# A change to a kernel

A Trainium2 kernel in Tile. Each change is traced through the code before it is run; then its result is given, and at the end why.

## The inputs

From the reference program:

~~~python
D_MODEL = 1024
BATCH = 1
SEQ = 2048
DEPTH = 1
GRID_W = 64
CTX_LEN = 256
D_MIX = D_MODEL
F_WIDTH = D_MIX // 4
N_FGROUPS = 4
FGROUP_DIM = F_WIDTH // N_FGROUPS
SSD_WIDTH = D_MIX - F_WIDTH
SSD_HEAD_DIM = 64
SSD_HEADS = SSD_WIDTH // SSD_HEAD_DIM
SSD_GROUPS = 4
HEADS_PER_GROUP = SSD_HEADS // SSD_GROUPS
D_STATE = 128
BC_WIDTH = SSD_GROUPS * D_STATE
CONV_DIM = SSD_WIDTH + 2 * BC_WIDTH
D_CONV = 7
CHUNK = 128
XBC_OFF = F_WIDTH + SSD_WIDTH
IN_WIDTH = XBC_OFF + CONV_DIM + 2 * SSD_HEADS
D_FF = -(-8 * D_MODEL // (3 * 256)) * 256
N_MOD = 6
EPS = 1e-6
kernel_name = 'fourier_ssd_hybrid_prefix_block'
_drawn_inputs = setup_inputs
def setup_inputs(seed: int = 0) -> dict:
    key = jax.random.key(seed)
    ks = jax.random.split(key, 24)
    nrm = lambda k, shape, fan_in: jax.random.normal(k, shape, jnp.float32) * fan_in ** -0.5
    gain = lambda k, n: 1.0 + 0.05 * jax.random.normal(k, (DEPTH, n), jnp.float32)
    dt0 = jnp.exp(jax.random.uniform(ks[10], (DEPTH, 2, SSD_HEADS), jnp.float32)
                  * (math.log(0.1) - math.log(0.001)) + math.log(0.001))
    return {
        'x': jax.random.normal(ks[0], (BATCH, SEQ, D_MODEL), jnp.float32),
        'c': jax.random.normal(ks[1], (BATCH, D_MODEL), jnp.float32),
        'ctx': jax.random.normal(ks[2], (BATCH, CTX_LEN, D_MODEL), jnp.float32),
        'c_ctx': jax.random.normal(ks[3], (D_MODEL,), jnp.float32),
        'w_ada': nrm(ks[4], (DEPTH, D_MODEL, N_MOD * D_MODEL), D_MODEL),
        'b_ada': 0.01 * jax.random.normal(ks[5], (DEPTH, N_MOD * D_MODEL), jnp.float32),
        'g_pre_mix': gain(ks[6], D_MODEL),
        'g_post_mix': gain(ks[7], D_MODEL),
        'g_pre_ffn': gain(ks[8], D_MODEL),
        'g_post_ffn': gain(ks[9], D_MODEL),
        'w_in': nrm(ks[11], (DEPTH, D_MODEL, IN_WIDTH), D_MODEL),
        'conv_w': nrm(ks[12], (DEPTH, CONV_DIM, D_CONV), D_CONV),
        'conv_b': 0.01 * jax.random.normal(ks[13], (DEPTH, CONV_DIM), jnp.float32),
        'dt_bias': dt0 + jnp.log(-jnp.expm1(-dt0)),
        'a_log': jnp.log(jax.random.uniform(ks[14], (DEPTH, 2, SSD_HEADS), jnp.float32, 1.0, 16.0)),
        'd_skip': 1.0 + 0.1 * jax.random.normal(ks[15], (DEPTH, SSD_HEADS), jnp.float32),
        'g_ssd': gain(ks[16], SSD_WIDTH),
        'w_out': nrm(ks[17], (DEPTH, D_MIX, D_MODEL), D_MIX),
        'w_gate': nrm(ks[18], (DEPTH, D_MODEL, D_FF), D_MODEL),
        'w_up': nrm(ks[19], (DEPTH, D_MODEL, D_FF), D_MODEL),
        'w_down': nrm(ks[20], (DEPTH, D_FF, D_MODEL), D_FF),
    }
def setup_inputs(seed=0):
    import zlib
    import numpy as np
    out = dict(_drawn_inputs(seed))
    spreads = {}
    factors = {'ctx': 5.439, 'c_ctx': 3.494, 'b_ada': 3.351, 'conv_b': 8.0, 'd_skip': 27.769}
    for name, (base, spread) in spreads.items():
        noise = np.random.default_rng([zlib.crc32(name.encode()), seed]).standard_normal(out[name].shape)
        drawn = base * np.exp(spread * noise) if base else spread * noise
        out[name] = __import__('jax').numpy.asarray(drawn.astype(out[name].dtype))
    for name, factor in factors.items():
        out[name] = (out[name] * factor).astype(out[name].dtype)
    return out
~~~

## The kernel

This version passes the check below. Parts that the changes do not touch are left out, as marked.

~~~python
# ... lines 1 to 5 stand in the diff
from concourse import mybir
from concourse._compat import with_exitstack
F32 = mybir.dt.float32
F32R = mybir.dt.float32r
BF16 = mybir.dt.bfloat16
I32 = mybir.dt.int32
AF = mybir.ActivationFunctionType
ALU = mybir.AluOpType
PSUM = bass.MemoryType.PSUM
DRAM = bass.MemoryType.DRAM
P = 128
D = 1024
KD = D // P
SEQ = 2048
CTX = 256
NCH = SEQ // P
HALF = 1024
ROW = 64
UF0, Z0, X0, B0, C0, DT0 = 0, 256, 1024, 1792, 2304, 2816
XB, BB, CB, ZB = 6, 4, 4, 6
NH = 12
HD = 64
NG = 4
HPG = 3
GW = HPG * HD
# ... lines 31 to 43 stand in the diff
    dft1 = np.zeros((2, HD, 2, 2, HD))
    f = np.arange(HD)
    ang = 2 * np.pi * ((f[:, None] * f[None, :]) % HD) / HD
    s = 1.0 / math.sqrt(SEQ * HD)
    for g in range(2):
# ... lines 49 to 55 stand in the diff
    l1 = np.arange(P)[None, None, None, :]
    a2 = 2 * np.pi * ((n1 * (16 * l1 + p + 4 * q)) % SEQ) / SEQ
    k_f = np.stack([np.cos(a2), np.sin(a2)], axis=3).astype(np.float32)
    return {"k_c": np.ascontiguousarray(k_c), "k_f": np.ascontiguousarray(k_f)}
@with_exitstack
def fourier_ssd_block(ctx, tc, a, dbg=None):
    nc = tc.nc
    V, S, G, T = nc.vector, nc.scalar, nc.gpsimd, nc.tensor
    dma = nc.sync.dma_start
    put = nc.scalar.dma_start
    stop_after = (dbg or {}).get("stop")
    x_d = a["x"].rearrange("b t d -> (b t) d")
# ... lines 68 to 70 left out
    w_out = a["w_out"].rearrange("l d c -> (l d) c")
# ... lines 72 to 75 left out
    cp = ctx.enter_context(tc.tile_pool(name="cp", bufs=1))
    dp = ctx.enter_context(tc.tile_pool(name="dp", bufs=1, space=DRAM))
    pm = ctx.enter_context(tc.tile_pool(name="pm", bufs=2, space=PSUM))
    ap = ctx.enter_context(tc.tile_pool(name="ap", bufs=2))
    wp = ctx.enter_context(tc.tile_pool(name="wp", bufs=2))
    gs = ExitStack()
    g_ = gs.enter_context(tc.tile_pool(name="g", bufs=2))
    px = gs.enter_context(tc.tile_pool(name="px", bufs=2, space=PSUM))
    def mm():
        return pm.tile([P, 2, 512], F32, tag="mm", name="mm")
    def pair():
        return px.tile([P, 2, 512], F32, tag="y", name="y", bufs=1)
    def bank():
        return px.tile([P, 512], F32, tag="a", name="a")
    def act(slot, dt=F32R, shape=(P, KD, 512)):
        return ap.tile(list(shape), dt, tag=slot, name="act" + slot)
    def scratch(name, shape):
        return dp.tile(shape, F32, tag=name, name=name)
    def wsplit(src, shape):
        raw = wp.tile(shape, F32, tag="raw", name="raw", bufs=4)
        dma(raw, src)
        hi = wp.tile(shape, F32R, tag="hi", name="hi")
        S.copy(hi, raw)
# ... lines 99 to 128 stand in the diff
        n = len(src)
        ssq = pool.tile([P, 4], F32, tag="ssq", name="ssq")
        xt = []
        for t in range(n):
            xx = pool.tile([P, D], F32, tag=tags[t], name="xt", bufs=4 if tags[t] == "xt" else 2)
            dma(xx, src[t])
            xt.append(xx)
        for t in range(n):
            jk = pool.tile([P, D], BF16, tag="v", name="junk")
            S.activation(jk, xt[t], AF.Square, accum_out=ssq[:, t : t + 1])
        rstd = rsqrt_cols(pool, ssq[:, 0:n], n, 1.0 / D)
        for t in range(n):
            V.tensor_scalar(xt[t], xt[t], rstd[:, t : t + 1], None, ALU.mult)
        return xt
    def modulate_split(pool, xt, hi, lo, scol, shcol, psum):
        n = len(xt)
        w = n * P
        for k in range(KD):
            ps = psum()
            for t in range(n):
                T.transpose(ps[:, t * P : (t + 1) * P], xt[t][:, k * P : (k + 1) * P], ident)
            v = pool.tile([P, 512], F32, tag="v", name="v")
            S.activation(v[:, 0:w], ps[:, 0:w], AF.Identity, bias=shcol[:, k : k + 1], scale=scol[:, k : k + 1])
            V.tensor_copy(hi[:, k, 0:w], v[:, 0:w])
            V.tensor_tensor(lo[:, k, 0:w], v[:, 0:w], hi[:, k, 0:w].bitcast(F32), op=ALU.subtract)
    def section_rows(sec, i=0):
        base = 0 if sec == 2 else sec * HALF + i * 512
        src = ctx_d if sec == 2 else x_d
# ... lines 157 to 161 left out
    pt = bank()
# ... lines 163 to 171 left out
    pt = bank()
# ... lines 173 to 175 left out
    gpre, gssd, convb, bcol = vcol[:, 0:8], vcol[:, 8:14], vcol[:, 14:28], vcol[:, 28:44]
# ... lines 177 to 182 left out
    dsk = cp.tile([P, NH], F32, name="dsk")
# ... lines 184 to 186 left out
    c4 = g_.tile([P, KD, 4], F32R, tag="lh", name="c4", bufs=1)
# ... lines 188 to 190 left out
    xt0 = None
    for kp in range(KD // 2):
# ... lines 193 to 197 left out
        for kk in range(2):
# ... lines 199 to 213 left out
    pt = bank()
# ... lines 215 to 220 left out
    V.tensor_tensor(mlo, mlo, bcol.unsqueeze(2).to_broadcast([P, 16, 2]), op=ALU.add)
# ... lines 222 to 226 left out
    mods_d = [scratch(f"mod{i}", [1, D]) for i in range(4)]
    def ada_steps():
        for i in range(4):
            acc = g_.tile([P, D], F32, tag="adacc", name="adacc", bufs=1)
            for kb in range(KD):
                wa = wp.tile([P, D], F32, tag="raw", name="adaw", bufs=4)
# ... lines 233 to 239 left out
            br = wp.tile([1, D], F32, tag="raw", name="br", bufs=4)
# ... lines 241 to 246 left out
            if i != 1:
                gr = wp.tile([1, D], F32, tag="raw", name="gr", bufs=4)
                dma(gr, a[{0: "g_post_mix", 2: "g_pre_ffn", 3: "g_post_ffn"}[i]])
                if i == 2:
                    V.scalar_tensor_tensor(br, br, 1.0, gr, ALU.add, ALU.mult)
                else:
                    V.tensor_tensor(br, br, gr, op=ALU.mult)
            dma(mods_d[i], br)
# ... lines 255 to 260 stand in the diff
    xtok_d = [scratch(f"xtok{h}", [8 if h < 2 else 2, P, XB * P]) for h in range(3)]
    btok_d = [scratch(f"btok{h}", [8 if h < 2 else 2, P, BB * P]) for h in range(3)]
    bT_d = [scratch(f"bT{h}", [BB, P, HALF]) for h in range(2)]
    cT_d = [scratch(f"cT{h}", [CB, P, HALF]) for h in range(2)]
    szT_d = [scratch(f"szT{h}", [ZB, P, HALF]) for h in range(2)]
    ufT_d = [[scratch(f"ufT{h}{j}", [P, HALF]) for j in range(2)] for h in range(2)]
    fT_d = [scratch(f"fT{j}", [P, SEQ]) for j in range(2)]
    hin_d = [scratch(f"hin{c}", [P, NH * HD]) for c in range(NCH)]
    def project(w, acts):
        hi, lo = w
        ps = mm()
        for i, (xh, xl, n) in enumerate(acts):
            for k in range(KD):
                for j, (wt, xx) in enumerate(((hi, xh), (hi, xl), (lo, xh))):
                    T.matmul(ps[:, i, 0:n], wt[:, k, :], xx[:, k, 0:n],
                             start=k == 0 and j == 0, stop=k == KD - 1 and j == 2)
        return ps.rearrange("p a b -> p (a b)")
    def dt_section(acts, sec):
        nch = 8 if sec < 2 else 2
        c0 = 8 * sec
        n24 = nch * 24
        raw = g_.tile([P, KD, 24], F32, tag="v", name="dtraw")
        dma(raw, w_in[:, :, DT0 : DT0 + 24])
        w48 = g_.tile([P, KD, 48], F32R, tag="lh", name="w48", bufs=1)
        S.copy(w48[:, :, 0:24], raw)
        V.tensor_tensor(w48[:, :, 24:48], raw, w48[:, :, 0:24].bitcast(F32), op=ALU.subtract)
        ps = pair()
        for i, (xh, xl, n) in enumerate(acts):
# ... lines 289 to 293 left out
        sb = g_.tile([48, HALF], F32, tag="tok", name="dt_sb")
        S.copy(sb[:, 0 : nch * P], ps[0:48].rearrange("p a b -> p (a b)")[:, 0 : nch * P])
        dtp = g_.tile([P, 6, 192], F32, tag="dtp", name="dtp", bufs=1)
# ... lines 297 to 300 left out
        def v3(t):
            return t.rearrange("p (c h) -> p c h", h=24)
        pt = bank()
# ... lines 304 to 307 left out
        S.activation(u, u, AF.Sigmoid, scale=-1.0)
        V.tensor_scalar(z, u, -1.0, 2.0, ALU.mult, ALU.add)
        V.reciprocal(z, z)
        V.tensor_tensor(z, u, z, op=ALU.mult)
        V.tensor_tensor(u, z, z, op=ALU.mult)
# ... lines 313 to 321 left out
        V.tensor_tensor(v3(da), v3(dt), b24(aneg), op=ALU.mult)
        yield
        ps = bank()
# ... lines 325 to 327 left out
        T.matmul(ps[:, n24 : 2 * n24], ones, da, start=True, stop=True)
        ac = q
        V.tensor_copy(ac, ps[:, 0:n24])
        V.tensor_tensor(z, ps[:, n24 : 2 * n24], ac, op=ALU.subtract)
        S.activation(z, z, AF.Exp)
        V.tensor_tensor(scs[:, c0 : c0 + nch, :].rearrange("p c h -> p (c h)"), z, dt, op=ALU.mult)
# ... lines 334 to 339 stand in the diff
            yield
            pt = bank()
            at = g_.tile([96, 2, P], F32, tag="v", name="dt_at")
            for i in range(2):
                T.transpose(pt[0:96, i * P : (i + 1) * P], ac[:, i * 96 : (i + 1) * 96], ident)
            V.tensor_copy(at.rearrange("r i q -> r (i q)"), pt[0:96, 0 : 2 * P])
# ... lines 346 to 349 left out
        acc = g_.tile([P, HALF], F32, tag="acc", name="acc")[:, 0:n]
# ... lines 351 to 363 left out
        st = g_.tile([P, HALF], F32, tag="tok", name="tok")[:, 0:n]
# ... lines 365 to 371 left out
    def column_block(kind, j, sec, ps):
# ... lines 373 to 377 left out
        elif kind == "B":
            acc = conv(ps, n, row, XB + j)
            if sec < 2:
                put(bT_d[sec][j], acc)
            return lambda: to_tokens(acc, n, btok_d[sec], j)
        elif kind == "C":
            put(cT_d[sec][j], conv(ps, n, row, XB + BB + j))
        elif kind == "z":
# ... lines 386 to 391 stand in the diff
            put(ufT_d[sec][j], uf)
    off = {"u": UF0, "z": Z0, "x": X0, "B": B0, "C": C0}
    def hb(t, n=HD):
        return t.unsqueeze(2).to_broadcast([P, t.shape[1], n])
    def heads(t):
        return t.rearrange("p (h e) -> p h e", e=HD)
    def weighted(ci, d, xt):
        xd = g_.tile([P, NH * HD], F32, tag="xd", name="xd", bufs=1)
        G.tensor_tensor(heads(xd), heads(xt), hb(scs[:, ci, d * NH : (d + 1) * NH]), op=ALU.mult)
        return xd
    def chunk_state(ci, d, xd, bt, h_prev, h):
        es = slice(d * NH, (d + 1) * NH)
        if h_prev is not None:
            G.tensor_tensor(heads(h), heads(h_prev), hb(hdec[:, ci, es]), op=ALU.mult)
        for hh in range(2):
            ps = bank()
            for gg in range(2):
                g = 2 * hh + gg
                T.matmul(ps[:, gg * GW : (gg + 1) * GW], bt[:, g * P : (g + 1) * P], xd[:, g * GW : (g + 1) * GW],
                         start=True, stop=True)
            hv = h[:, hh * 2 * GW : (hh + 1) * 2 * GW]
            if h_prev is None:
                V.tensor_copy(hv, ps[:, 0 : 2 * GW])
            else:
                V.tensor_tensor(hv, hv, ps[:, 0 : 2 * GW], op=ALU.add)
        return h
    def new_h():
        return g_.tile([P, NH * HD], F32, tag="h", name="h")
    hstate = {"f": None, "b": None}
    hbfin_d = scratch("hbfin", [P, NH * HD])
    def load_tok(c):
        sec, i = (2, c - NCH) if c >= NCH else divmod(c, 8)
        xt = g_.tile([P, NH * HD], F32, tag="l_x", name="l_x")
        dma(xt, xtok_d[sec][i])
        bt = g_.tile([P, BB * P], F32, tag="l_b", name="l_b")
        dma(bt, btok_d[sec][i])
        return xt, bt
# ... lines 429 to 440 left out
            h = g_.tile([P, NH * HD], F32, tag="dtp", name="hc", bufs=1)
# ... lines 442 to 503 left out
                gg = g_.tile([P, 4, 256], F32, tag="acc", name="gg")
# ... lines 505 to 516 left out
    blocks = light[:2]
# ... lines 518 to 522 left out
    def prep_section(sec, i, slot, xt=None, tags=("xt",) * 4):
        s = 1 if sec == 2 else 0
        if xt is None:
            xt = load_norm(g_, section_rows(sec, i), tags)
        hi, lo = act(slot), act(slot)
        modulate_split(g_, xt, hi, lo, scc[:, s, :], shc[:, s, :], bank)
        return hi, lo, len(xt) * P
    ada = ada_steps()
    fnet = iter(())
    wq = {}
    def want(bi):
        if bi < len(blocks) and bi not in wq and blocks[bi][0] != "dt":
# ... lines 535 to 727 stand in the diff
        src = w_down[2 * fp * P : 2 * (fp + 1) * P, n * 512 : (n + 1) * 512]
        return src.rearrange("(f p) c -> p f c", p=P), [P, 2, 512]
    stream = []
    for _ in order:
        stream += [up_src(i, f) for f in range(NF) for i in range(2)]
        stream += [down_src(n, fp) for n in range(2) for fp in range(NF // 2)]
    ready = {}
    pos = [0]
    def fetch(n):
        for i in range(pos[0], min(pos[0] + n, len(stream))):
            if i not in ready:
                ready[i] = wsplit(*stream[i])
    def next_w():
# ... lines 741 to 746 stand in the diff
        rs = rsqrt_cols(p3, ss, 4, 1.0 / D)
        for t in range(4):
            x2 = p3.tile([P, D], F32, tag="xt", name="fx", bufs=4)
            dma(x2, x2_d[4 * b + t])
            V.scalar_tensor_tensor(os_[t], os_[t], rs[:, t : t + 1], gffn, ALU.mult, ALU.mult)
            V.tensor_tensor(os_[t], os_[t], x2, op=ALU.add)
            dma(out_d[(4 * b + t) * P : (4 * b + t + 1) * P, :], os_[t])
    def finish_last(b, os_, sq, acc):
        x2s = []
        for t in range(4):
            x2 = p3.tile([P, D], F32, tag="xt", name="fx", bufs=4)
            dma(x2, x2_d[4 * b + t])
            x2s.append(x2)
        for t in range(4):
            at = acc[t // 2][:, t % 2, :]
            jk = p3.tile([P, 512], BF16, tag="fjk", name="fjk")
            S.activation(jk, at, AF.Square, accum_out=sq[:, t, 1:2])
            ss = p3.tile([P, 1], F32, tag="fss", name="fss")
            V.tensor_tensor(ss, sq[:, t, 0:1], sq[:, t, 1:2], op=ALU.add)
            rs = rsqrt_cols(p3, ss, 1, 1.0 / D)
            for n, src in ((1, at), (0, os_[t][:, 0:512])):
                ot = os_[t][:, n * 512 : (n + 1) * 512]
# ... lines 769 to 781 stand in the diff
            sg = p3.tile([P, 512], F32, tag="sg", name="sg")
            S.activation(sg, ps[:, 0, :], AF.Silu)
            V.tensor_tensor(sg, ps[:, 1, :], sg, op=ALU.mult)
            th, tl_ = hh[f // 8][:, f % 8, :], hl[f // 8][:, f % 8, :]
            S.copy(th, sg)
            V.tensor_tensor(tl_, sg, th.bitcast(F32), op=ALU.subtract)
# ... lines 788 to 790 left out
        sq = p3.tile([P, 4, 2], F32, tag="fsq", name="fsq")
        res = None
        for n in range(2):
# ... lines 794 to 808 left out
            for t in range(4):
                ot = os_[t][:, n * 512 : (n + 1) * 512]
                V.tensor_copy(ot, acc[t // 2][:, t % 2, :])
                jk = p3.tile([P, 512], BF16, tag="fjk", name="fjk")
                S.activation(jk, ot, AF.Square, accum_out=sq[:, t, n : n + 1])
            if n == 0:
# ... lines 815 to 824 stand in the diff
        "conv_w", "conv_b", "dt_bias", "a_log", "d_skip", "g_ssd", "w_out", "w_gate", "w_up", "w_down"]
def kernel(**inputs):
    import concourse.bacc as _bacc
    from concourse.bass_utils import run_bass_kernel_spmd as _run
    nc = _bacc.Bacc("TRN2", target_bir_lowering=False, num_devices=1, dynamic_dma_scratch_size=1024)
    arrays, args = {}, {}
# ... lines 831 to 840 left out
~~~

## The check

Each version is built for the chip and then run in the instruction-level simulator with its race detector on. The run must end, and the outputs must be finite and agree with the reference within bounds. A version can fail by a data race, a semaphore race, a deadlock, NaN or inf, wrong values, a read of memory that it has not written, or a refusal by the build. The simulator fills memory that was never written with NaN and refuses most reads of bytes that still belong to an earlier tile. Tile gives a tile its slot at its first write; tiles of one tag take their slots in the order in which the code first writes them, while other ready work may be reordered; a deadlock over slots is found when the kernel is built. The race detector takes semaphore waits and drains, with what follows from them, as order. Queue order serves between TensorE's matmuls and transposes, except in the row-tile case below; on another engine it does not order a compute instruction's write after an earlier compute instruction's read, whatever the distance. It also counts as data races, when nothing orders them, two engines on one PSUM bank and 32-partition quadrant, reads included; two matmuls from different row tiles of one tiling mode into one bank and quadrant; and two Pool instructions in which different Q7 cores both read or both write the same 16 partitions, the cores being counted from each operand's start partition. A wait on an engine's compute instruction covers its earlier compute instructions. Most reads of SBUF or PSUM bytes last written under another tensor's name are refused, padding included.

## Change 1, to the kernel above

~~~diff
--- before.py
+++ after.py
@@ -1,5 +1,6 @@
 import math
 from contextlib import ExitStack
+from types import SimpleNamespace
 import numpy as np
 import concourse.bass as bass
 import concourse.tile as tile
@@ -31,13 +32,11 @@
 DFF = 2816
 NF = DFF // P
 EPS = 1e-6
-BIG = 3.0e38
 def shape_constants():
     i = np.arange(P)
     le = (i[:, None] <= i[None, :]).astype(np.float32)
     ge = np.ascontiguousarray(le.T)
     ident = np.eye(P, dtype=np.float32)
-    mask = [np.where(m > 0, np.float32(BIG), np.float32(-BIG)).astype(np.float32) for m in (le, ge)]
     fold = np.zeros((P, 24), np.float32)
     fold[:24] = np.eye(24)
     fold[24:48] = np.eye(24)
@@ -49,7 +48,7 @@
         dft1[g, :, 0, g, :] = np.cos(ang) * s
         dft1[g, :, 1, g, :] = -np.sin(ang) * s
     dft1 = dft1.reshape(P, 4 * HD).astype(np.float32)
-    k_c = np.concatenate([ident, le, ge, mask[0], mask[1], fold, dft1], axis=1)
+    k_c = np.concatenate([ident, le, ge, fold, dft1], axis=1)
     n1 = np.arange(P)[:, None, None, None]
     p = np.arange(4)[None, :, None, None]
     q = np.arange(4)[None, None, :, None]
@@ -99,30 +98,41 @@
         lo = wp.tile(shape, F32R, tag="lo", name="lo")
         V.tensor_tensor(lo, raw, hi.bitcast(F32), op=ALU.subtract)
         return hi, lo
-    def rsqrt_cols(pool, ssq, n, scale):
-        ms = pool.tile([P, n], F32, tag="rq_ms", name="rq_ms")
+    def rsqrt_steps(pool, ssq, n, scale, out):
+        ms = pool.tile([P, n], F32, tag="rq_ms", name="rq_ms", bufs=3)
         V.tensor_scalar(ms, ssq, scale, EPS, ALU.mult, ALU.add)
-        ih = pool.tile([P, n], I32, tag="rq_ih", name="rq_ih")
+        yield
+        ih = pool.tile([P, n], I32, tag="rq_ih", name="rq_ih", bufs=3)
         V.tensor_scalar(ih, ms.bitcast(I32), 1, None, ALU.logical_shift_right)
-        yi = pool.tile([P, n], I32, tag="rq_yi", name="rq_yi")
+        yield
+        yi = pool.tile([P, n], I32, tag="rq_yi", name="rq_yi", bufs=3)
         V.tensor_scalar(yi, ih, -1, 0x5F3759DF, ALU.mult, ALU.add)
+        yield
         V.tensor_scalar(ms, ms, -0.5, None, ALU.mult)
+        yield
         y = yi.bitcast(F32)
         for it in range(3):
-            t = pool.tile([P, n], F32, tag="rq_t", name="rq_t")
+            t = pool.tile([P, n], F32, tag="rq_t", name="rq_t", bufs=3)
             V.tensor_tensor(t, y, y, op=ALU.mult)
+            yield
             V.tensor_tensor(t, t, ms, op=ALU.mult)
-            yn = pool.tile([P, n], F32, tag="rq_y", name="rq_y")
+            yield
+            yn = pool.tile([P, n], F32, tag="rq_y", name="rq_y", bufs=7)
             V.scalar_tensor_tensor(yn, t, 1.5, y, ALU.add, ALU.mult)
             y = yn
-        return y
-    kc = cp.tile([P, 5 * P + 24 + 256], F32, name="kc")
+            yield
+        out.append(y)
+    def rsqrt_cols(pool, ssq, n, scale):
+        out = []
+        for _ in rsqrt_steps(pool, ssq, n, scale, out):
+            pass
+        return out[0]
+    kc = cp.tile([P, 3 * P + 24 + 256], F32, name="kc")
     nc.scalar.dma_start(kc, a["k_c"])
     ident = kc[:, 0:P]
     tri = (kc[:, P : 2 * P], kc[:, 2 * P : 3 * P])
-    mask = kc[:, 3 * P : 5 * P].rearrange("p (d q) -> p d q", d=2)
-    fold = kc[0:48, 5 * P : 5 * P + 24]
-    dft1 = kc[:, 5 * P + 24 :]
+    fold = kc[0:48, 3 * P : 3 * P + 24]
+    dft1 = kc[:, 3 * P + 24 :]
     ones = cp.tile([P, P], F32, name="ones")
     V.memset(ones, 1.0)
     def load_norm(pool, src, tags=("xt",) * 4):
@@ -255,6 +265,7 @@
             yield
     lda = cp.tile([P, NCH, 24], F32, name="lda")
     eacs = cp.tile([P, NCH, 24], F32, name="eacs")
+    dtb1 = cp.tile([P, NCH, NH], F32, name="dtb1")
     scs = cp.tile([P, NCH + 2, 24], F32, name="scs")
     hdec = cp.tile([P, NCH + 2, 24], F32, name="hdec")
     acs_d = [scratch(f"acsd{h}", [8 * 24, P]) for h in range(2)]
@@ -334,6 +345,7 @@
         S.activation(hdec[:, c0 : c0 + nch, :].rearrange("p c h -> p (c h)"), ps[:, n24 : 2 * n24], AF.Exp)
         if sec < 2:
             S.activation(eacs[:, c0 : c0 + nch, :].rearrange("p c h -> p (c h)"), ac, AF.Exp)
+            V.tensor_copy(dtb1[:, c0 : c0 + nch, :], v3(dt)[:, :, NH:])
             V.tensor_scalar(u, dt, 1.2e-38, None, ALU.max)
             S.activation(u, u, AF.Ln)
             V.tensor_tensor(lda[:, c0 : c0 + nch, :].rearrange("p c h -> p (c h)"), u, ac, op=ALU.subtract)
@@ -386,6 +398,7 @@
             sz = g_.tile([P, HALF], F32, tag="tok", name="sz")
             S.activation(sz, ps, AF.Silu)
             put(szT_d[sec][j], sz)
+            last_sz[:] = [sz]
         elif kind == "u":
             uf = g_.tile([P, HALF], F32, tag="tok", name="uf")
             S.copy(uf, ps)
@@ -535,193 +548,7 @@
             kind, j, sec = blocks[bi]
             c0 = off[kind] + j * P
             wq[bi] = wsplit(w_in[:, :, c0 : c0 + P], [P, KD, P])
-    scans, dts, late = [], [], None
-    want(0)
-    want(1)
-    acts = {0: [prep_section(0, 0, "A", xt0)]}
-    acts[0].append(prep_section(0, 1, "B", None, ("u", "u", "acc", "acc")))
-    acts[2] = [prep_section(2, 0, "C", None, ("tok", "tok"))]
-    for bi, (kind, j, sec) in enumerate(blocks):
-        for l in range(3):
-            want(bi + l)
-        if kind == "C" and sec == 0 and j == 0:
-            acts[1] = [prep_section(1, 0, "C")]
-        if kind == "dt":
-            if sec == 1:
-                acts[1].append(prep_section(1, 1, "A"))
-            dts.append(dt_section(acts[sec], sec))
-            next(dts[-1])
-            continue
-        ps = project(wq.pop(bi), acts[sec])
-        if late:
-            late()
-        late = column_block(kind, j, sec, ps)
-        if dts and next(dts[0], 0) == 0:
-            dts.pop(0)
-        if bi > 1:
-            next(ada, None)
-        next(fnet, None)
-        if kind == "u" and j == 1 and sec == 1:
-            fnet = fourier_steps()
-        if kind == "x" and j == XB - 1:
-            scans.append((bi + 1, scan_steps(sec)))
-        if scans and scans[0][0] < bi and next(scans[0][1], 0) == 0:
-            scans.pop(0)
-    for it in [ada, fnet] + [f for _, f in scans]:
-        for _ in it:
-            pass
-    x2_d = [scratch(f"x2{c}", [P, D]) for c in range(NCH)]
-    mcol = cp.tile([P, 16], F32, name="mcol")
-    wo = [[act(slot) for _ in range(2)] for slot in ("B", "A")]
-    wo_hi, wo_lo = [w[0] for w in wo], [w[1] for w in wo]
-    gmix = g_.tile([P, D], F32, tag="dtp", name="gmix", bufs=1)
-    dma(gmix, mods_d[0].rearrange("a d -> (a d)").partition_broadcast(P))
-    h_b = new_h()
-    dma(h_b, hbfin_d)
-    hs = {"b": h_b}
-    def chunk_a(c):
-        s, i = divmod(c, 8)
-        cs = slice(i * P, (i + 1) * P)
-        xt, bt = load_tok(c)
-        hf = g_.tile([P, NH * HD], F32, tag="lh", name="l_h", bufs=1)
-        dma(hf, hin_d[c])
-        bT = g_.tile([P, BB, P], F32, tag="v", name="l_bT")
-        dma(bT, bT_d[s].rearrange("g n q -> n g q")[:, :, cs])
-        cT = g_.tile([P, CB, P], F32, tag="l_cT", name="l_cT")
-        dma(cT, cT_d[s].rearrange("g n q -> n g q")[:, :, cs])
-        sz = g_.tile([P, ZB, P], F32, tag="tok", name="l_sz")
-        dma(sz, szT_d[s].rearrange("j f q -> f j q")[:, :, cs])
-        off = g_.tile([P, D], F32, tag="u", name="off")
-        fch = off[:, NH * HD :].rearrange("p (j q) -> p j q", j=2)
-        off = off[:, 0 : NH * HD]
-        for j in range(2):
-            dma(fch[:, j, :], fT_d[j][:, c * P : (c + 1) * P])
-        xr = wp.tile([P, D], F32, tag="raw", name="xr", bufs=4)
-        dma(xr, x_d[c * P : (c + 1) * P, :])
-        ps = bank()
-        for g in range(NG):
-            T.matmul(ps[:, g * P : (g + 1) * P], bT[:, g, :], cT[:, g, :], start=True, stop=True)
-        sc = g_.tile([P, NG, P], F32, tag="sc", name="sc")
-        S.copy(sc.rearrange("p g q -> p (g q)"), ps)
-        offb = g_.tile([P, NH * HD], F32, tag="adacc", name="offb", bufs=1)
-        for d, h, t in ((0, hf, off), (1, hs["b"], offb)):
-            for hh in range(2):
-                ps = bank()
-                for gg in range(2):
-                    g = 2 * hh + gg
-                    T.matmul(ps[:, gg * GW : (gg + 1) * GW], cT[:, g, :], h[:, g * GW : (g + 1) * GW],
-                             start=True, stop=True)
-                e0 = d * NH + hh * 6
-                V.tensor_tensor(heads(t[:, hh * 2 * GW : (hh + 1) * 2 * GW]), heads(ps[:, 0 : 2 * GW]),
-                                hb(eacs[:, c, e0 : e0 + 6]), op=ALU.mult)
-        G.tensor_tensor(off, off, offb, op=ALU.add)
-        G.tensor_tensor(heads(offb), heads(xt), hb(dsk), op=ALU.mult)
-        G.tensor_tensor(off, off, offb, op=ALU.add)
-        if c > 0:
-            hs["b"] = chunk_state(c, 1, weighted(c, 1, xt), bt, hs["b"], new_h())
-        return xt, sc, off, sz, fch, xr
-    def chunk_b(c, xt, sc, off, sz, fch, xr):
-        s, i = divmod(c, 8)
-        yT = pair().rearrange("p a b -> p (a b)")
-        for j in range(XB):
-            T.matmul(yT[:, j * P : (j + 1) * P], off[:, j * P : (j + 1) * P], ident, start=j % 4 == 0, stop=False)
-        av = acs_d[s][i * 24 : (i + 1) * 24].rearrange("(d h) q -> d h q", d=2)
-        for g in range(NG):
-            ab = g_.tile([P, 2, HPG, P], F32, tag="xt", name="ab", bufs=4)
-            for d in range(2):
-                dma(ab[:, d], av[d, g * HPG : (g + 1) * HPG].partition_broadcast(P))
-            V.tensor_tensor(ab, ab, mask.unsqueeze(2).to_broadcast([P, 2, HPG, P]), op=ALU.min)
-            for d in range(2):
-                for r in range(HPG):
-                    e = d * NH + g * HPG + r
-                    S.activation(ab[:, d, r, :], ab[:, d, r, :], AF.Exp, bias=lda[:, c, e : e + 1])
-            w = ab[:, 0]
-            V.tensor_tensor(w, w, ab[:, 1], op=ALU.add)
-            V.tensor_tensor(w, w, sc[:, g, :].unsqueeze(1).to_broadcast([P, HPG, P]), op=ALU.mult)
-            for r in range(HPG):
-                h = g * HPG + r
-                T.matmul(yT[(h % 2) * HD : (h % 2 + 1) * HD, (h // 2) * P : (h // 2 + 1) * P],
-                         xt[:, h * HD : (h + 1) * HD], w[:, r, :], start=False, stop=h in (6, 7, NH - 2, NH - 1))
-        yg = g_.tile([P, ZB, P], F32, tag="acc", name="yg")
-        V.tensor_tensor(yg.rearrange("p j q -> p (j q)"), yT[:, 0 : ZB * P], sz.rearrange("p j q -> p (j q)"), op=ALU.mult)
-        yh = wp.tile([P, KD, P], F32R, tag="hi", name="yh")
-        yl = wp.tile([P, KD, P], F32R, tag="lo", name="yl")
-        S.copy(yh[:, 2:, :], yg)
-        V.tensor_tensor(yl[:, 2:, :], yg, yh[:, 2:, :].bitcast(F32), op=ALU.subtract)
-        S.copy(yh[:, 0:2, :], fch)
-        V.tensor_tensor(yl[:, 0:2, :], fch, yh[:, 0:2, :].bitcast(F32), op=ALU.subtract)
-        sq = off.rearrange("p (j q) -> p j q", j=ZB)
-        S.activation(sq, yg, AF.Square)
-        V.tensor_tensor(sq[:, 0:3], sq[:, 0:3], sq[:, 3:6], op=ALU.add)
-        V.tensor_tensor(sq[:, 0], sq[:, 0], sq[:, 1], op=ALU.add)
-        sm = sq[:, 0]
-        V.tensor_tensor(sm, sq[:, 0], sq[:, 2], op=ALU.add)
-        return yh, yl, sm, xr
-    def out_mm(ps, yh, yl, ks):
-        for n in range(2):
-            for k in ks:
-                for j, (a_, w_) in enumerate(((yh, wo_hi[n]), (yl, wo_hi[n]), (yh, wo_lo[n]))):
-                    T.matmul(ps[:, n, :], a_[:, k, :], w_[:, k, :], start=k == ks[0] and j == 0,
-                             stop=k == ks[-1] and j == 2)
-        return ps.rearrange("p a b -> p (a b)")
-    def chunk_c(c, yh, yl, sm, xr):
-        pf = out_mm(mm(), yh, yl, (0, 1))
-        o = wp.tile([P, D], F32, tag="raw", name="o", bufs=4)
-        S.copy(o, pf)
-        ps = bank()
-        T.matmul(ps[:, 0:1], sm, ones[:, 0:1], start=True, stop=True)
-        rs = rsqrt_cols(g_, ps[:, 0:1], 1, 1.0 / (NH * HD))
-        pyo = out_mm(mm(), yh, yl, range(2, KD))
-        V.scalar_tensor_tensor(o, pyo, rs, o, ALU.mult, ALU.add)
-        jk = g_.tile([P, D], BF16, tag="v", name="jk")
-        sq = g_.tile([P, 1], F32, tag="sq1", name="sq1")
-        S.activation(jk, o, AF.Square, accum_out=sq)
-        rs = rsqrt_cols(g_, sq, 1, 1.0 / D)
-        V.scalar_tensor_tensor(o, o, rs, gmix, ALU.mult, ALU.mult)
-        V.tensor_tensor(xr, xr, o, op=ALU.add)
-        dma(x2_d[c], xr)
-    pend = chunk_a(NCH - 1)
-    for n in range(2):
-        for kp in range(KD // 2):
-            raw = wp.tile([P, 2, 512], F32, tag="raw", name="wo", bufs=4)
-            dma(raw, w_out[2 * kp * P : 2 * (kp + 1) * P, n * 512 : (n + 1) * 512].rearrange("(k p) c -> p k c", p=P))
-            for kk in range(2):
-                k = 2 * kp + kk
-                g = ones[:, 0:1] if k < 2 else gssd[:, k - 2 : k - 1]
-                S.activation(wo_hi[n][:, k, :], raw[:, kk, :], AF.Copy, scale=g)
-                V.scalar_tensor_tensor(wo_lo[n][:, k, :], raw[:, kk, :], g, wo_hi[n][:, k, :].bitcast(F32),
-                                       ALU.mult, ALU.subtract)
-    for c in range(NCH - 1, -1, -1):
-        cur = pend
-        if c > 0:
-            pend = chunk_a(c - 1)
-        chunk_c(c, *chunk_b(c, *cur))
-    if stop_after == 2:
-        for c in range(NCH):
-            dma(a["x2"][c], x2_d[c])
-        gs.close()
-        return
-    mr = g_.tile([16, P], F32, tag="v", name="mr")
-    dma(mr[0:8, :], mods_d[1].rearrange("a (k p) -> (a k) p", p=P))
-    dma(mr[8:16, :], mods_d[2].rearrange("a (k p) -> (a k) p", p=P))
-    pt = bank()
-    T.transpose(pt[:, 0:16], mr, ident[0:16, 0:16])
-    V.tensor_copy(mcol, pt[:, 0:16])
-    def ffn_prep(pool, b, psum):
-        xt = load_norm(pool, [x2_d[4 * b + t] for t in range(4)])
-        hi, lo = act("C"), act("C")
-        modulate_split(pool, xt, hi, lo, mcol[:, 8:16], mcol[:, 0:8], psum)
-        return hi, lo
     order = [3, 2, 1, 0]
-    cur = ffn_prep(g_, order[0], bank)
-    gs.close()
-    p3s = ExitStack()
-    p3 = p3s.enter_context(tc.tile_pool(name="p3", bufs=2, reuse_waits="tile"))
-    pac = p3s.enter_context(tc.tile_pool(name="pac", bufs=2, space=PSUM, reuse_waits="tile"))
-    def fmm(which):
-        return (pm if which == 0 else pac).tile([P, 2, 512], F32, tag="mm", name="fmm")
-    gffn = p3.tile([P, D], F32, name="gffn", bufs=1)
-    dma(gffn, mods_d[3].rearrange("a d -> (a d)").partition_broadcast(P))
     def up_src(i, f):
         return (w_gate, w_up)[i][:, :, f * P : (f + 1) * P], [P, KD, P]
     def down_src(n, fp):
@@ -741,6 +568,406 @@
         fetch(2)
         pos[0] += 1
         return ready.pop(pos[0] - 1)
+    x2_d = [scratch(f"x2{c}", [P, D]) for c in range(NCH)]
+    mcol = cp.tile([P, 16], F32, name="mcol")
+    wo_hi, wo_lo, hs = [], [], {}
+    ordered = {mybir.EngineType.PE, mybir.EngineType.DVE, mybir.EngineType.Activation, mybir.EngineType.Pool}
+    def steps(gen, n=99):
+        for _ in range(n):
+            if next(gen, 0) == 0:
+                return
+    def chunk_loads(c):
+        ch = SimpleNamespace(c=c)
+        s, i = divmod(c, 8)
+        cs = slice(i * P, (i + 1) * P)
+        ch.xt, ch.bt = load_tok(c)
+        ch.hf = g_.tile([P, NH * HD], F32, tag="lh", name="l_h", bufs=1)
+        dma(ch.hf, hin_d[c])
+        ch.bT = g_.tile([P, BB, P], F32, tag="v", name="l_bT")
+        dma(ch.bT, bT_d[s].rearrange("g n q -> n g q")[:, :, cs])
+        ch.cT = g_.tile([P, CB, P], F32, tag="l_cT", name="l_cT")
+        dma(ch.cT, cT_d[s].rearrange("g n q -> n g q")[:, :, cs])
+        off = g_.tile([P, D], F32, tag="u", name="off")
+        ch.off = off[:, 0 : NH * HD]
+        ch.fch = off[:, NH * HD :].rearrange("p (j q) -> p j q", j=2)
+        for j in range(2):
+            dma(ch.fch[:, j, :], fT_d[j][:, c * P : (c + 1) * P])
+        return ch
+    def gate_load(ch):
+        s, i = divmod(ch.c, 8)
+        src = szT_d[s].rearrange("j f q -> f j q")[:, :, i * P : (i + 1) * P]
+        ch.sz = g_.tile([P, ZB, P], F32, tag="tok", name="l_sz")
+        if last_sz:
+            dma(ch.sz[:, 0 : ZB - 1, :], src[:, 0 : ZB - 1, :])
+            S.copy(ch.sz[:, ZB - 1, :], last_sz.pop()[:, i * P : (i + 1) * P])
+        else:
+            dma(ch.sz, src)
+    def decay_loads(ch):
+        s, i = divmod(ch.c, 8)
+        av = acs_d[s][i * 24 : (i + 1) * 24].rearrange("(d h) q -> d h q", d=2)
+        ch.ab = []
+        for g in range(NG):
+            ab = g_.tile([P, 2, HPG, P], F32, tag="xt", name="ab", bufs=4)
+            for d in range(2):
+                dma(ab[:, d], av[d, g * HPG : (g + 1) * HPG].partition_broadcast(P))
+            ch.ab.append(ab)
+    def fourier_split(ch):
+        ch.yh = wp.tile([P, KD, P], F32R, tag="hi", name="yh")
+        ch.yl = wp.tile([P, KD, P], F32R, tag="lo", name="yl")
+        S.copy(ch.yh[:, 0:2, :], ch.fch)
+        G.tensor_tensor(ch.yl[:, 0:2, :], ch.fch, ch.yh[:, 0:2, :].bitcast(F32), op=ALU.subtract)
+    def state_prep(ch):
+        ch.h = hs["b"]
+        if ch.c > 0:
+            ch.xd = weighted(ch.c, 1, ch.xt)
+            hs["b"] = new_h()
+            G.tensor_tensor(heads(hs["b"]), heads(ch.h), hb(hdec[:, ch.c, NH:]), op=ALU.mult)
+    def scores(ch):
+        ps = bank()
+        for g in range(NG):
+            T.matmul(ps[:, g * P : (g + 1) * P], ch.bT[:, g, :], ch.cT[:, g, :], start=True, stop=True)
+        ch.sc = g_.tile([P, NG, P], F32, tag="sc", name="sc")
+        S.copy(ch.sc.rearrange("p g q -> p (g q)"), ps)
+        ch.dg = g_.tile([P, NG, P], F32, tag="v", name="dg")
+        G.tensor_tensor(ch.dg, ch.sc, ident.unsqueeze(1).to_broadcast([P, NG, P]), op=ALU.mult)
+    def state_terms(ch):
+        ch.offb = g_.tile([P, NH * HD], F32, tag="adacc", name="offb", bufs=1)
+        for d, h, t in ((0, ch.hf, ch.off), (1, ch.h, ch.offb)):
+            for hh in range(2):
+                ps = bank()
+                for gg in range(2):
+                    g = 2 * hh + gg
+                    T.matmul(ps[:, gg * GW : (gg + 1) * GW], ch.cT[:, g, :], h[:, g * GW : (g + 1) * GW],
+                             start=True, stop=True)
+                e0 = d * NH + hh * 6
+                V.tensor_tensor(heads(t[:, hh * 2 * GW : (hh + 1) * 2 * GW]), heads(ps[:, 0 : 2 * GW]),
+                                hb(eacs[:, ch.c, e0 : e0 + 6]), op=ALU.mult)
+                yield
+        if ch.c > 0:
+            for hh in range(2):
+                ps = bank()
+                for gg in range(2):
+                    g = 2 * hh + gg
+                    T.matmul(ps[:, gg * GW : (gg + 1) * GW], ch.bt[:, g * P : (g + 1) * P],
+                             ch.xd[:, g * GW : (g + 1) * GW], start=True, stop=True)
+                hv = hs["b"][:, hh * 2 * GW : (hh + 1) * 2 * GW]
+                V.tensor_tensor(hv, hv, ps[:, 0 : 2 * GW], op=ALU.add)
+                yield
+    def skip_terms(ch):
+        ds = g_.tile([P, NG], F32, tag="ds", name="ds")
+        V.reduce_sum(ds, ch.dg, axis=mybir.AxisListType.X)
+        dq = g_.tile([P, NH], F32, tag="dq", name="dq")
+        V.tensor_tensor(dq.rearrange("p (g r) -> p g r", r=HPG), dtb1[:, ch.c, :].rearrange("p (g r) -> p g r", r=HPG),
+                        ds.unsqueeze(2).to_broadcast([P, NG, HPG]), op=ALU.mult)
+        V.tensor_tensor(dq, dq, dsk, op=ALU.add)
+        yield
+        G.tensor_tensor(ch.off, ch.off, ch.offb, op=ALU.add)
+        G.tensor_tensor(heads(ch.offb), heads(ch.xt), hb(dq), op=ALU.mult)
+        G.tensor_tensor(ch.off, ch.off, ch.offb, op=ALU.add)
+    def decay_shift(ch, g):
+        for d in range(2):
+            for r in range(HPG):
+                e = d * NH + g * HPG + r
+                S.activation(ch.ab[g][:, d, r, :], ch.ab[g][:, d, r, :], AF.Identity, bias=lda[:, ch.c, e : e + 1])
+    def decay_pick(ch, g):
+        w = ch.ab[g][:, 1]
+        V.copy_predicated(w, tri[0].bitcast(I32).unsqueeze(1).to_broadcast([P, HPG, P]), ch.ab[g][:, 0])
+        S.activation(w, w, AF.Exp)
+    def decay_scores(ch, g):
+        w = ch.ab[g][:, 1]
+        V.tensor_tensor(w, w, ch.sc[:, g, :].unsqueeze(1).to_broadcast([P, HPG, P]), op=ALU.mult)
+    def weights(ch):
+        decay_shift(ch, 0)
+        yield
+        for g in range(NG):
+            if g + 1 < NG:
+                decay_shift(ch, g + 1)
+            decay_pick(ch, g)
+            yield
+            if g > 0:
+                decay_scores(ch, g - 1)
+                yield
+        decay_scores(ch, NG - 1)
+        yield
+    def outputs_mm(ch):
+        ch.yT = pair().rearrange("p a b -> p (a b)")
+        for j in range(XB):
+            T.matmul(ch.yT[:, j * P : (j + 1) * P], ch.off[:, j * P : (j + 1) * P], ident, start=j % 4 == 0, stop=False)
+        for h in range(NH):
+            T.matmul(ch.yT[(h % 2) * HD : (h % 2 + 1) * HD, (h // 2) * P : (h // 2 + 1) * P],
+                     ch.xt[:, h * HD : (h + 1) * HD], ch.ab[h // HPG][:, 1, h % HPG, :],
+                     start=False, stop=h in (6, 7, NH - 2, NH - 1))
+    def gate(ch):
+        ch.yg = g_.tile([P, ZB, P], F32, tag="acc", name="yg")
+        V.tensor_tensor(ch.yg.rearrange("p j q -> p (j q)"), ch.yT[:, 0 : ZB * P],
+                        ch.sz.rearrange("p j q -> p (j q)"), op=ALU.mult)
+        S.copy(ch.yh[:, 2:, :], ch.yg)
+    def gate_split(ch):
+        V.tensor_tensor(ch.yl[:, 2:, :], ch.yg, ch.yh[:, 2:, :].bitcast(F32), op=ALU.subtract)
+        ch.sq = ch.off.rearrange("p (j q) -> p j q", j=ZB)
+        S.activation(ch.sq, ch.yg, AF.Square)
+    def square_sums(ch):
+        sq = ch.sq
+        V.tensor_tensor(sq[:, 0:3], sq[:, 0:3], sq[:, 3:6], op=ALU.add)
+        V.tensor_tensor(sq[:, 0], sq[:, 0], sq[:, 1], op=ALU.add)
+        V.tensor_tensor(sq[:, 0], sq[:, 0], sq[:, 2], op=ALU.add)
+    def out_mm(ps, ch, ks, n):
+        for k in ks:
+            for j, (a_, w_) in enumerate(((ch.yh, wo_hi[n]), (ch.yl, wo_hi[n]), (ch.yh, wo_lo[n]))):
+                T.matmul(ps[:, n, :], a_[:, k, :], w_[:, k, :], start=k == ks[0] and j == 0,
+                         stop=k == ks[-1] and j == 2)
+    def fourier_mm(ch):
+        ch.pf = mm()
+        for n in range(2):
+            out_mm(ch.pf, ch, (0, 1), n)
+    def fourier_out(ch):
+        if ch.c > 0:
+            ch.o = wp.tile([P, D], F32, tag="raw", name="o", bufs=4)
+        else:
+            ch.o = g_.tile([P, D], F32, tag="acc", name="o")
+        S.copy(ch.o, ch.pf.rearrange("p a b -> p (a b)"))
+    def group_norm(ch):
+        ps = bank()
+        T.matmul(ps[:, 0:1], ch.sq[:, 0], ones[:, 0:1], start=True, stop=True)
+        ch.r1 = []
+        return rsqrt_steps(g_, ps[:, 0:1], 1, 1.0 / (NH * HD), ch.r1)
+    def mix_out(ch):
+        V.scalar_tensor_tensor(ch.o, ch.py.rearrange("p a b -> p (a b)"), ch.r1[0], ch.o, ALU.mult, ALU.add)
+        jk = g_.tile([P, D], BF16, tag="v", name="jk")
+        sq = g_.tile([P, 1], F32, tag="sq1", name="sq1")
+        S.activation(jk, ch.o, AF.Square, accum_out=sq)
+        ch.r2 = []
+        return rsqrt_steps(g_, sq, 1, 1.0 / D, ch.r2)
+    def mix_scale(ch):
+        V.scalar_tensor_tensor(ch.o, ch.o, ch.r2[0], hs["gmix"], ALU.mult, ALU.mult)
+    def residual_load(ch):
+        if ch.c > 1:
+            ch.xr = wp.tile([P, D], F32, tag="raw", name="xr", bufs=4)
+        else:
+            ch.xr = g_.tile([P, D], F32, tag="u", name="xr")
+        dma(ch.xr, x_d[ch.c * P : (ch.c + 1) * P, :])
+    def residual(ch, engine):
+        engine.tensor_tensor(ch.xr, ch.xr, ch.o, op=ALU.add)
+        dma(x2_d[ch.c], ch.xr)
+    def tile_norm(t):
+        xn = g_.tile([P, D], F32, tag="acc", name="xn")
+        dma(xn, x2_d[NCH - 4 + t])
+        sq = g_.tile([P, 1], F32, tag="sq2", name="sq2")
+        jk = f_hi[:, :, t * P : (t + 1) * P]
+        S.activation(jk, xn.rearrange("p (k q) -> p k q", k=KD), AF.Square, accum_out=sq)
+        yield
+        rs = []
+        for _ in rsqrt_steps(g_, sq, 1, 1.0 / D, rs):
+            yield
+        V.tensor_scalar(xn, xn, rs[0], None, ALU.mult)
+        prep["xn"] = xn
+    def tile_modulate(xn):
+        for kk in range(0, KD, 4):
+            ps = bank()
+            v = xn[:, kk * P : (kk + 4) * P].rearrange("p (k q) -> p k q", k=4)
+            for k in range(4):
+                T.transpose(ps[:, k * P : (k + 1) * P], xn[:, (kk + k) * P : (kk + k + 1) * P], ident)
+            for k in range(4):
+                S.activation(v[:, k, :], ps[:, k * P : (k + 1) * P], AF.Identity,
+                             bias=mcol[:, kk + k : kk + k + 1], scale=mcol[:, 8 + kk + k : 9 + kk + k])
+    def tile_split(xn, t):
+        v = xn.rearrange("p (k q) -> p k q", k=KD)
+        hi, lo = (f[:, :, t * P : (t + 1) * P] for f in (f_hi, f_lo))
+        V.tensor_copy(hi, v)
+        yield
+        G.tensor_tensor(lo, v, hi.bitcast(F32), op=ALU.subtract)
+        yield
+    def first_product(xs, res):
+        fetch(1)
+        ps = mm()
+        whi, wlo = ready[0]
+        for half in range(2):
+            for k in range(4 * half, 4 * half + 4):
+                for j, (wt, xx) in enumerate(((whi, xs[0]), (whi, xs[1]), (wlo, xs[0]))):
+                    T.matmul(ps[:, 0, :], wt[:, k, :], xx[:, k, :], start=k == 0 and j == 0, stop=k == KD - 1 and j == 2)
+            yield
+        res.append(ps)
+    idle = iter(())
+    prep = {}
+    last_sz = []
+    def chunk_front(ch):
+        fourier_split(ch)
+        state_prep(ch)
+        scores(ch)
+        steps(state_terms(ch))
+        steps(skip_terms(ch))
+    def chunk_step(c, ch, nx, pv, ppv):
+        if nx:
+            state_prep(nx)
+        outputs_mm(ch)
+        if nx:
+            decay_loads(nx)
+            gate_load(nx)
+        r2 = mix_out(pv) if pv else idle
+        if ppv:
+            mix_scale(ppv)
+        w = st = sk = idle
+        tn = prep.get("tn", idle)
+        if nx:
+            scores(nx)
+            w, st, sk = weights(nx), state_terms(nx), skip_terms(nx)
+        steps(r2, 2)
+        gate(ch)
+        if ppv:
+            residual(ppv, G if nx else V)
+        gate_split(ch)
+        fourier_mm(ch)
+        if c == 0:
+            next(first)
+        steps(w, 1)
+        fourier_out(ch)
+        steps(sk, 1)
+        steps(r2, 2)
+        for _ in range(4):
+            steps(st, 1)
+            steps(r2, 1)
+            steps(tn, 1)
+        steps(sk)
+        for _ in range(2):
+            steps(w, 1)
+            steps(st, 1)
+            steps(tn, 1)
+        square_sums(ch)
+        sp = prep.pop("split", idle)
+        steps(sp, 1)
+        ch.py = mm()
+        out_mm(ch.py, ch, range(2, KD), 0)
+        if pv:
+            residual_load(pv)
+        r1 = group_norm(ch)
+        steps(w, 1)
+        steps(r2, 2)
+        steps(w, 1)
+        for _ in range(6):
+            steps(r1, 2)
+            steps(w, 1)
+            steps(r2, 1)
+            steps(tn, 1)
+        steps(r1)
+        steps(r2)
+        if nx:
+            fourier_split(nx)
+        steps(sp)
+        if c in (11, 8, 5, 2):
+            tile_modulate(prep["xn"])
+            prep["split"] = tile_split(prep.pop("xn"), (c - 2) // 3)
+        if c in (13, 10, 7, 4):
+            prep["tn"] = tile_norm((c - 4) // 3)
+            next(prep["tn"])
+        out_mm(ch.py, ch, range(2, KD), 1)
+    def load_wo(n, slot):
+        wo_hi.append(act(slot))
+        wo_lo.append(act(slot))
+        for kp in range(KD // 2):
+            raw = wp.tile([P, 2, 512], F32, tag="raw", name="wo", bufs=4)
+            dma(raw, w_out[2 * kp * P : 2 * (kp + 1) * P, n * 512 : (n + 1) * 512].rearrange("(k p) c -> p k c", p=P))
+            for kk in range(2):
+                k = 2 * kp + kk
+                g = ones[:, 0:1] if k < 2 else gssd[:, k - 2 : k - 1]
+                S.activation(wo_hi[n][:, k, :], raw[:, kk, :], AF.Copy, scale=g)
+                V.scalar_tensor_tensor(wo_lo[n][:, k, :], raw[:, kk, :], g, wo_hi[n][:, k, :].bitcast(F32),
+                                       ALU.mult, ALU.subtract)
+    def begin_outputs():
+        hs["b"] = new_h()
+        dma(hs["b"], hbfin_d)
+        hs["gmix"] = g_.tile([P, D], F32, tag="dtp", name="gmix", bufs=1)
+        dma(hs["gmix"], mods_d[0].rearrange("a d -> (a d)").partition_broadcast(P))
+        mr = g_.tile([16, P], F32, tag="v", name="mr")
+        dma(mr[0:8, :], mods_d[1].rearrange("a (k p) -> (a k) p", p=P))
+        dma(mr[8:16, :], mods_d[2].rearrange("a (k p) -> (a k) p", p=P))
+        pt = bank()
+        T.transpose(pt[:, 0:16], mr, ident[0:16, 0:16])
+        V.tensor_copy(mcol, pt[:, 0:16])
+    pend = []
+    scans, dts, late = [], [], None
+    want(0)
+    want(1)
+    acts = {0: [prep_section(0, 0, "A", xt0)]}
+    acts[0].append(prep_section(0, 1, "B", None, ("u", "u", "acc", "acc")))
+    acts[2] = [prep_section(2, 0, "C", None, ("tok", "tok"))]
+    for bi, (kind, j, sec) in enumerate(blocks):
+        for l in range(3):
+            want(bi + l)
+        if kind == "C" and sec == 0 and j == 0:
+            acts[1] = [prep_section(1, 0, "C")]
+        if kind == "dt":
+            if sec == 1:
+                acts[1].append(prep_section(1, 1, "A"))
+            dts.append(dt_section(acts[sec], sec))
+            next(dts[-1])
+            continue
+        if bi == len(blocks) - 2:
+            for it in [ada, fnet] + [f for _, f in scans]:
+                for _ in it:
+                    pass
+            begin_outputs()
+            pend.append(chunk_loads(NCH - 1))
+            chunk_front(pend[0])
+        if bi == len(blocks) - 1:
+            load_wo(0, "B")
+            decay_loads(pend[0])
+            steps(weights(pend[0]))
+        ps = project(wq.pop(bi), acts[sec])
+        if late:
+            late()
+        late = column_block(kind, j, sec, ps)
+        if dts and next(dts[0], 0) == 0:
+            dts.pop(0)
+        if bi > 1:
+            next(ada, None)
+        next(fnet, None)
+        if kind == "u" and j == 1 and sec == 1:
+            fnet = fourier_steps()
+        if kind == "x" and j == XB - 1:
+            scans.append((bi + 1, scan_steps(sec)))
+        if scans and scans[0][0] < bi and next(scans[0][1], 0) == 0:
+            scans.pop(0)
+    load_wo(1, "C")
+    f_hi, f_lo = act("A"), act("A")
+    ps0 = []
+    first = first_product((f_hi, f_lo), ps0)
+    ch, pv, ppv = pend[0], None, None
+    gate_load(ch)
+    nx = chunk_loads(NCH - 2)
+    with tc.manual_schedule(engines=ordered):
+        for c in range(NCH - 1, -1, -1):
+            chunk_step(c, ch, nx, pv, ppv)
+            if c == 1:
+                fetch(1)
+            ppv, pv, ch, nx = pv, ch, nx, chunk_loads(c - 2) if c > 1 else None
+        steps(first)
+        fetch(2)
+        residual_load(pv)
+        r2 = mix_out(pv)
+        mix_scale(ppv)
+        residual(ppv, V)
+        steps(r2)
+        mix_scale(pv)
+        residual(pv, V)
+    if stop_after == 2:
+        for c in range(NCH):
+            dma(a["x2"][c], x2_d[c])
+        gs.close()
+        return
+    def ffn_prep(pool, b, psum):
+        xt = load_norm(pool, [x2_d[4 * b + t] for t in range(4)])
+        hi, lo = act("A"), act("A")
+        modulate_split(pool, xt, hi, lo, mcol[:, 8:16], mcol[:, 0:8], psum)
+        return hi, lo
+    cur = f_hi, f_lo
+    gs.close()
+    p3s = ExitStack()
+    p3 = p3s.enter_context(tc.tile_pool(name="p3", bufs=2, reuse_waits="tile"))
+    pac = p3s.enter_context(tc.tile_pool(name="pac", bufs=2, space=PSUM, reuse_waits="tile"))
+    def fmm(which):
+        return (pm if which == 0 else pac).tile([P, 2, 512], F32, tag="mm", name="fmm")
+    gffn = p3.tile([P, D], F32, name="gffn", bufs=1)
+    dma(gffn, mods_d[3].rearrange("a d -> (a d)").partition_broadcast(P))
     def finish(b, os_, sq):
         ss = p3.tile([P, 4], F32, tag="fss", name="fss")
         V.tensor_tensor(ss, sq[:, :, 0], sq[:, :, 1], op=ALU.add)
@@ -769,13 +996,16 @@
                 V.scalar_tensor_tensor(ot, src, rs, gffn[:, n * 512 : (n + 1) * 512], ALU.mult, ALU.mult)
                 V.tensor_tensor(ot, ot, x2s[t][:, n * 512 : (n + 1) * 512], op=ALU.add)
             dma(out_d[(4 * b + t) * P : (4 * b + t + 1) * P, :], os_[t])
-    def ffn(b, xh, xl, gu, nxt, prev, last):
-        hh = [act("B"), act("B"), act("A")]
-        hl = [act("A")] + [p3.tile([P, KD, 512], F32R, tag="actx", name="actx") for _ in range(2)]
+    def ffn(b, xh, xl, gu, nxt, prev, last, begun=None):
+        hh = [act("B"), act("B"), act("C")]
+        hl = [act("C")] + [p3.tile([P, KD, 512], F32R, tag="actx", name="actx") for _ in range(2)]
         for f in range(NF):
-            ps = fmm(gu)
+            ps = begun or fmm(gu)
             for i in range(2):
                 whi, wlo = next_w()
+                if begun:
+                    begun = None
+                    continue
                 for k in range(KD):
                     for j, (wt, xx) in enumerate(((whi, xh), (whi, xl), (wlo, xh))):
                         T.matmul(ps[:, i, :], wt[:, k, :], xx[:, k, :], start=k == 0 and j == 0, stop=k == KD - 1 and j == 2)
@@ -815,10 +1045,9 @@
                 res = nxt()
         return res, lambda: finish(b, os_, sq)
     gu, prev = 0, None
-    fetch(2)
     for n, b in enumerate(order):
         nxt = (lambda: ffn_prep(p3, order[n + 1], lambda: fmm(1 - gu)[:, 0, :])) if n < 3 else (lambda: None)
-        cur, prev = ffn(b, *cur, gu, nxt, prev, n == 3)
+        cur, prev = ffn(b, *cur, gu, nxt, prev, n == 3, ps0.pop() if n == 0 else None)
         gu = 1 - gu
     p3s.close()
 _INS = ["x", "c", "ctx", "c_ctx", "w_ada", "b_ada", "g_pre_mix", "g_post_mix", "g_pre_ffn", "g_post_ffn", "w_in",
~~~

### Trace

1. Hunks in order.
- Constants: `mask` and `BIG` go; `k_c` narrows.
- `rsqrt_cols` becomes the generator `rsqrt_steps`; tags `rq_ms`, `rq_ih`, `rq_yi`, `rq_t` get 3 slots, `rq_y` 7.
- `kc` gets offsets 3P.
- New `dtb1` [128,16,12], filled in `dt_section`.
- `last_sz` keeps the last z tile (tag `tok`).
- The output phase becomes a chunk pipeline under `tc.manual_schedule`, touching tags `u`, `v`, `tok`, `acc`, `xt`, `raw`, `hi`, `lo`, `h`, `xd`, `lh`, PSUM `mm`, `y`, `a`, and act slots A, B, C.
- `ffn` takes `begun`, and slots A and C swap roles.

2. Constants. ident, le, ge, fold, dft1 give 3·128+24+256 = 664 columns; `kc` is `3 * P + 24 + 256` = 664. `fold` sits at 384..407 and `dft1` from 408. Agrees. Any other use of `mask` would be in left-out lines.

3. Does dropping the masks change values? Formerly both triangles included the diagonal and were added after Exp. Now `copy_predicated` takes direction 0 where le is nonzero (1.0 has nonzero bits as I32) and direction 1 elsewhere, then applies Exp. The diagonal loses the backward term. That term is exp(ac + ln dt − ac) = dt, times the score's diagonal. `dg = sc * ident`, `reduce_sum` gives it per token, `dq = dtb1*ds + dsk` restores it, and `dtb1` copies `v3(dt)[:, :, NH:]`, the backward heads, before any later overwrite on the printed lines. Rows of `sc` and of `off` are both tokens. Values stay the same apart from rounding. All operands start at partition 0 in SBUF.

4. Generator counts: does any chain stop short? `weights` yields 1 + (1+2+2+2) + 1 = 9; a step advances it 1+2+1+1+6 = 11 times. `state_terms` yields 6; it gets 4+2. `skip_terms`' second part runs after four `st` advances, so both `off` and `offb` are written. `r1` and `r2` are drained. `tile_norm` yields 14: one at creation, 12 in the next step, the rest early in the step after. With creation at c=13, `prep["xn"]` is set in step 11, before `tile_modulate` at the end of step 11; likewise 10→8, 7→5, 4→2.

5. Does `tile_norm` read `x2_d` before it is written? At c=13, t=3 reads `x2_d[15]`; chunk 15 is `ppv` in step 13 and `residual` precedes. c=10 reads 14, c=7 reads 13, c=4 reads 12, all stored earlier. Splits run at c=10, 7, 4, 1, so `f_hi` and `f_lo` are complete before `next(first)` at c=0.

6. Slots in the loop, where four engines keep code order.
- `mm`: in step c `py(c+1)` is read by `mix_out` before `fourier_mm`; `pf` is freed by `fourier_out` before `py`. At c=0 `pf`, the first product, then `py` after `pf` is freed: two.
- `y`: one slot; `gate(c)` precedes the next `outputs_mm`.
- `a`: each bank is read soon after; in `group_norm` only `w` and `r2` steps intervene, which take no bank.
- `raw`: `o(c)`, `o(c+1)`, `xr(c+1)` are three; `fetch(1)` at c=1 makes four.
- `hi`/`lo`: `yh(c)` and `yh(c-1)`; at the end of c=1 the dead `yh(1)` yields to the fetched weight.

7. `acc`: `xn` lives from step 13 to step 10 while `yg(12)`, `yg(11)` and `yg(10)` are written. Two slots, one held by `xn`; each `yg` dies at `gate_split`, before the next. Allocation comes from free slots, so `xn` does not block. At c=0 the last `xn` is dead, leaving room for `yg(0)` and `o(0)`.

8. `v` holds `bT(nx)`, then `jk`, then `dg`; `bT` is freed by the scores matmul, and `jk` by its own write. `u`: `off(c)` ends with `group_norm`'s matmul, before `chunk_loads(c-2)`; `xr` of chunks 1 and 0 takes freed slots. `tok`: `sz(ch)` and `sz(nx)`. `xt`: four `ab` tiles are read by `outputs_mm` before `decay_loads(nx)`. `h`: two live. `lh`: `hf(c-1)` is read in step c before `hf(c-2)` loads. `xd` is read in the preceding step.

9. Scratch `rq_*`: at most three chains (`r1`, `r2`, `tn`) run together. `rq_ms`, `rq_t`: three. `rq_y`: two per chain, six, and the earlier results are consumed at the step's start. Within 7.

10. Before the loop, at `len(blocks)-2`: `want` has already split weights of both remaining blocks, filling `hi`. `fourier_split` writes `yh(15)` third. Does this hang? Its slot frees after `project` of the current block, later in the code but outside `manual_schedule`; that matmul needs only its weights, `acts` and an `mm` bank, none waiting on `yh`. Other ready work may be reordered, so it proceeds.

11. Are the drained scans complete there? If block `len-3` left a deferred `late`, it has not yet run. Which kind that block is stands in left-out lines, as do the order of `blocks` and the completion of `dts`. If the two last blocks are z of section 1, nothing that `chunk_front` reads depends on them; `last_sz` indexing j = ZB−1, i = 7 fits that order. The printed lines show no fault.

12. Act slots: `load_wo(0,"B")` takes slot B, `load_wo(1,"C")` writes over section 1's first half after the loop, and A goes to `f_hi`, `f_lo`. In `ffn`, `hh` takes B, B, C and `hl[0]` C; the next activations use A. Two each. The Square writing its unused result into `f_hi` precedes the V copy there, and both overlap only tile t, an order Tile tracks.

13. `begun`: `ps0` holds the gate product from `ready[0]` in column half 0. In `ffn`, i=0 pops that weight and continues; i=1 multiplies into half 1, a separate bank. `begun` is then None, so f=1 takes `fmm(gu)`. The tile is in `pm`, which outlives `gs`.

14. Legality: the Pool additions (`residual`, `dg`, `yl`, `lo`) read and write SBUF only; the Trainium skill's PSUM page forbids Pool any PSUM access, and none appears. PSUM evacuations are on S or V. Space: `kc` loses 1024 bytes, `dtb1` adds 768, and the small tiles add a few hundred; growth is slight.

15. Weighing: no printed line gives an unordered access, a slot cycle or a changed value. The riskiest new access is `chunk_front` ahead of the last two blocks, with `yh(15)` waiting behind their weights; it closes because `project` does not depend on it. What remains uncertain is the block order. The forecast is a pass.

Verdict before the run: it passes the check (chance of passing: 77 in 100).

### Result

The version passed the check.

## Why change 1 passed

A near version deadlocked:

~~~text
DeadlockException: Deadlock detected!
Tile l_x_7933 (needed by I-7934, InstDMACopy from kernel.py::438) is waiting for a slot of tag 'l_x' (without tag= or offset=, a tile's tag is its name) of pool 'g' (bufs=2); all of that tag's slots are held by l_x_7390, l_x_7660.
Tile rq_ms_7590 (needed by I-7591, InstTensorScalarPtr from kernel.py::103) is waiting for a slot of tag 'rq_ms' (without tag= or offset=, a tile's tag is its name) of pool 'g' (bufs=2); all of that tag's slots are held by rq_ms_7454, rq_ms_7501.
Tile l_h_7937 (needed by I-7938, InstDMACopy from kernel.py::585) is waiting for a slot of tag 'lh' of pool 'g' (bufs=1); all of that tag's slots are held by l_h_7664.
[cut]
~~~

From that version to this one (the hunks that bear on the fault; 8 others are left out):

~~~diff
--- before.py
+++ after.py
@@ -100,11 +100,11 @@
         return hi, lo
     def rsqrt_steps(pool, ssq, n, scale, out):
-        ms = pool.tile([P, n], F32, tag="rq_ms", name="rq_ms")
+        ms = pool.tile([P, n], F32, tag="rq_ms", name="rq_ms", bufs=3)
         V.tensor_scalar(ms, ssq, scale, EPS, ALU.mult, ALU.add)
         yield
-        ih = pool.tile([P, n], I32, tag="rq_ih", name="rq_ih")
+        ih = pool.tile([P, n], I32, tag="rq_ih", name="rq_ih", bufs=3)
         V.tensor_scalar(ih, ms.bitcast(I32), 1, None, ALU.logical_shift_right)
         yield
-        yi = pool.tile([P, n], I32, tag="rq_yi", name="rq_yi")
+        yi = pool.tile([P, n], I32, tag="rq_yi", name="rq_yi", bufs=3)
         V.tensor_scalar(yi, ih, -1, 0x5F3759DF, ALU.mult, ALU.add)
         yield
@@ -113,10 +113,10 @@
         y = yi.bitcast(F32)
         for it in range(3):
-            t = pool.tile([P, n], F32, tag="rq_t", name="rq_t")
+            t = pool.tile([P, n], F32, tag="rq_t", name="rq_t", bufs=3)
             V.tensor_tensor(t, y, y, op=ALU.mult)
             yield
             V.tensor_tensor(t, t, ms, op=ALU.mult)
             yield
-            yn = pool.tile([P, n], F32, tag="rq_y", name="rq_y", bufs=6)
+            yn = pool.tile([P, n], F32, tag="rq_y", name="rq_y", bufs=7)
             V.scalar_tensor_tensor(yn, t, 1.5, y, ALU.add, ALU.mult)
             y = yn
~~~

The tightest place is the scratch of `rsqrt_steps` inside `tc.manual_schedule`, where VectorE keeps code order and three chains interleave. When `r1` writes its first `ms`, `r2` has advanced 2+2+4+2 = 10 times. Its last read of `ms` is the 12th operation (`V.tensor_tensor(t, t, ms, op=ALU.mult)` of the third pass). `tn` has done 6 rsqrt operations and still needs its own `ms`. So three `rq_ms` tiles are live, and `bufs=3` holds them.

In the near version `rq_ms` took the pool's two slots. Its `chunk_step` is not printed. If its chains interleaved as they do here, two chains held both slots when `r1` needed a third, and the releasing reads came later in the same fixed VectorE order. The message shows the shortage itself: `rq_ms_7590` waits, with `rq_ms_7454` and `rq_ms_7501` holding. It does not name the chains, so `r2` and `tn` as the holders are likely, read from the code of the passing version. `l_x_7933` and `l_h_7937` are later loads, likely stalled behind it.

`rq_t` has the same need: `r1`'s first `t` is written while `r2`'s third and `tn`'s are still to be read, so two slots would likely have starved next (not run).

The deciding rule, one slot per live tile with a fixed engine order, comes from the code and the message. The near version gave no program.

On a chip. No chip run of this version is shown, and a pass in the simulator leaves that open.

The trace in hindsight. The forecast was right. Step 9 decided it: three chains at once, with `rq_ms` and `rq_t` at three slots. It gave only the number of chains and did not recount which operations overlap; the recount (10 of `r2`, 6 of `tn`, then `r1`'s first) confirms it. Step 15 put the main risk at `yh(15)`, while the near version broke at the scratch of step 9. Steps 2 and 11 rested on left-out lines, the other uses of `mask` and the order of `blocks`; the pass settles both, and the `yh(15)` doubt of step 10.

To carry over. When helper chains are interleaved as generators under a fixed engine order, find for each scratch tag how many tiles are still to be read, in code order, at each new first write, and compare that with the tag's `bufs`.
